# A change to a kernel

A Trainium2 kernel in raw Bass. Each change is traced through the code before it is run; then its result is given, and at the end why.

## The inputs

From the reference program:

~~~python
D_MODEL = 1024
BATCH = 1
SEQ = 256
DEPTH = 1
NSA_HEADS = 8
NSA_KV_GROUPS = 2
NSA_HPG = NSA_HEADS // NSA_KV_GROUPS
NSA_HEAD_DIM = 64
NSA_WIDTH = NSA_HEADS * NSA_HEAD_DIM
NSA_KV_WIDTH = NSA_KV_GROUPS * NSA_HEAD_DIM
CMP_BLK = 32
CMP_STRIDE = 16
CMP_HID = 256
SEL_BLK = 64
N_SEL = 16
WINDOW = 512
Q_BLK = 128
ROPE_THETA = 10000.0
GDN_HEADS = 4
GDN_HEAD_DIM = 128
GDN_WIDTH = GDN_HEADS * GDN_HEAD_DIM
CONV_K = 4
GDN_CHUNK = 64
MIX_WIDTH = NSA_WIDTH + GDN_WIDTH
IN_SPLITS = (NSA_WIDTH, 6 * NSA_KV_WIDTH, 3 * NSA_HEADS, 3 * GDN_WIDTH, GDN_WIDTH, GDN_HEADS, GDN_HEADS)
IN_COLS = NSA_WIDTH + 6 * NSA_KV_WIDTH + 3 * NSA_HEADS + 4 * GDN_WIDTH + 2 * GDN_HEADS
PEER_HEADS = 8
PEER_TOPK = 16
N_KEYS = 128
N_EXPERTS = N_KEYS * N_KEYS
PEER_DKEY = 256
PEER_TBLK = 128
NEG_INF = -1e30
FORCE = 1e4
kernel_name = 'hybrid_nsa_gdn_peer'
_drawn_inputs = setup_inputs
def setup_inputs(seed: int = 0) -> dict:
    key = jax.random.key(seed)
    ks = jax.random.split(key, 20)
    f32 = jnp.float32
    nrm = lambda k, shape, s: jax.random.normal(k, shape, f32) * s
    dt = jnp.exp(jax.random.uniform(ks[10], (DEPTH, GDN_HEADS), f32, math.log(1e-3), math.log(1e-1)))
    return {
        'x': nrm(ks[0], (BATCH, SEQ, D_MODEL), 1.0),
        'attn_norm': 1.0 + nrm(ks[1], (DEPTH, D_MODEL), 0.02),
        'w_in': nrm(ks[2], (DEPTH, D_MODEL, IN_COLS), D_MODEL ** -0.5),
        'nsa_q_gain': 1.0 + nrm(ks[3], (DEPTH, NSA_HEAD_DIM), 0.02),
        'nsa_k_gain': 1.0 + nrm(ks[4], (DEPTH, 3, NSA_HEAD_DIM), 0.02),
        'cmp_pos': nrm(ks[5], (DEPTH, 2, CMP_BLK, NSA_HEAD_DIM), 0.1),
        'cmp_w1': nrm(ks[6], (DEPTH, 2, CMP_BLK * NSA_HEAD_DIM, CMP_HID), (CMP_BLK * NSA_HEAD_DIM) ** -0.5),
        'cmp_w2': nrm(ks[7], (DEPTH, 2, CMP_HID, NSA_HEAD_DIM), CMP_HID ** -0.5),
        'gdn_conv': nrm(ks[8], (DEPTH, CONV_K, 3 * GDN_WIDTH), CONV_K ** -0.5),
        'gdn_a_log': jnp.log(jax.random.uniform(ks[9], (DEPTH, GDN_HEADS), f32, 1.0, 16.0)),
        'gdn_dt_bias': dt + jnp.log(-jnp.expm1(-dt)),
        'gdn_out_gain': 1.0 + nrm(ks[11], (DEPTH, GDN_HEAD_DIM), 0.02),
        'w_out': nrm(ks[12], (DEPTH, MIX_WIDTH, D_MODEL), MIX_WIDTH ** -0.5),
        'ffn_norm': 1.0 + nrm(ks[13], (DEPTH, D_MODEL), 0.02),
        'peer_w_query': nrm(ks[14], (DEPTH, D_MODEL, PEER_HEADS * PEER_DKEY), D_MODEL ** -0.5),
        'peer_subkeys': nrm(ks[15], (DEPTH, 2, N_KEYS, PEER_DKEY // 2), (PEER_DKEY // 2) ** -0.5),
        'peer_u': nrm(ks[16], (DEPTH, N_EXPERTS, D_MODEL), D_MODEL ** -0.5),
        'peer_v': nrm(ks[17], (DEPTH, N_EXPERTS, D_MODEL), 0.5),
    }
def setup_inputs(seed=0):
    import zlib
    import numpy as np
    out = dict(_drawn_inputs(seed))
    spreads = {}
    factors = {'nsa_q_gain': 4.114, 'nsa_k_gain': 4.711}
    for name, (base, spread) in spreads.items():
        noise = np.random.default_rng([zlib.crc32(name.encode()), seed]).standard_normal(out[name].shape)
        drawn = base * np.exp(spread * noise) if base else spread * noise
        out[name] = jnp.asarray(drawn.astype(out[name].dtype))
    for name, factor in factors.items():
        out[name] = (out[name] * factor).astype(out[name].dtype)
    return out
~~~

## The kernel

This version passes the check below. Parts that the changes do not touch are left out, as marked.

~~~python
import math
import numpy as np
import concourse.bass as bass
from concourse import mybir
from concourse.alu_op_type import AluOpType as ALU
from contextlib import ExitStack
F32 = mybir.dt.float32
F32R = mybir.dt.float32r
U32 = mybir.dt.uint32
BF16 = mybir.dt.bfloat16
ACT = mybir.ActivationFunctionType
AX = mybir.AxisListType
P = 128
D, S = 1024, 256
DC = D // P
NT = S // P
HEADS, GROUPS, DH = 8, 2, 64
CMP_BLK, CMP_STRIDE, CMP_HID = 32, 16, 256
NCMP = S // CMP_STRIDE - CMP_BLK // CMP_STRIDE + 1
NC16 = 16
THETA = 10000.0
GH, GD, CONV_K, CHUNK = 4, 128, 4, 64
GW = GH * GD
PH, TOPK, NKEYS = 8, 16, 128
NEG = -1e30
LOWEST = -3.0e38
EPS = 1e-6
SLOT = DC * 512
MISC = 2 * GROUPS * DH + 3 * HEADS + 2 * GH
LEVELS = 6
CONST = {}
def _layout(table, widths):
    at = 0
    for name, n in widths:
        table[name] = (at, at + n)
        at += n
    return at
NCONST = _layout(CONST, [("upper", P), ("nlower", P), ("strict", P), ("nm0", P), ("nm0t", P)]
# ... lines 39 to 41 left out
PARAM = {}
NPARAM = _layout(PARAM, [("gains", 12 * DH), ("kg0", DH), ("outg", GD), ("alog", GH), ("dtb", GH), ("conv", 12 * CONV_K), ("pos", 2 * CMP_BLK // 2), ("w2", 2 * 2 * DH)])
def constants():
    c = np.zeros((P, NCONST), np.float32)
    def put(name, a):
        lo, hi = CONST[name]
        c[:a.shape[0], lo:hi] = a.reshape(a.shape[0], -1)
# ... lines 49 to 70 left out
    def rope(pos):
        a = pos.astype(np.float32)[..., None] * inv
        return np.concatenate([np.cos(a)] * 2, -1), np.concatenate([-np.sin(a), np.sin(a)], -1)
    cos, sin = rope(t.T)
    put("cos", cos)
    put("sin", sin)
    cos, sin = rope(np.concatenate([ends, ends]))
# ... lines 78 to 82 left out
def keep_constants():
    c = np.zeros((P, 2 * P), np.float32)
    c[:, :P] = np.eye(P)
    c[:, P:] = np.arange(P)[None, :]
    return c
def units():
    out = [(0, br, h, 4) for br in range(2) for h in (0, 4)]
    return out + [(1, br, h, 2) for br in range(2) for h in range(0, 8, 2)]
UNITS = units()
def job_list():
    jobs = [("misc", 0), ("ssq",), ("misc", 1), ("rrow",), ("qkv", 0), ("qkv", 1), ("gcol",), ("qkv", 2), ("gb", 0),
            ("gb", 1), ("qkv", 3), ("l2", 0), ("l2", 1), ("l2b", 0), ("l2b", 1), ("qkv", 4), ("l2", 2), ("l2", 3),
            ("l2b", 2), ("l2b", 3), ("qkv", 5), ("kk", 0), ("kk", 1), ("qp", 0), ("at", 0), ("at", 1), ("qp", 1),
            ("kq", 0), ("kq", 1), ("kvp", 0), ("ktok", 0), ("ktok", 1), ("kvp", 1), ("vtok", 0), ("vtok", 1), ("zp", 0)]
    gdn = []
    for l in range(1, LEVELS):
        gdn += [[("w", l, 0), ("w", l, 1)], [("pa", l, 0), ("pb", l, 0), ("pa", l, 1), ("pb", l, 1)]]
    gdn += [[("u", 0), ("wt", 0), ("u", 1), ("wt", 1)], [("kv", 0)]]
    for c in range(1, 4):
        gdn += [[("vn", c)], [("o1", c)] + ([("kv", c)] if c < 3 else [])]
        if c % 2:
            gdn[-1] += [("o2", c // 2)]
    nsa = [("kvct", 0), ("kvct", 1), ("qt", 0), ("kt", 0), ("zp", 1), ("qt", 1), ("kt", 1)]
    nsa += [("h1", 0), ("h1", 1), ("c2k",), ("c2v",), ("s", 0), ("s", 1), ("kct",), ("sc", 0), ("sc", 1)]
    tail = []
    for u in range(len(UNITS) + 2):
        if u >= 2:
            tail.append(("o", u - 2))
        if u < len(UNITS):
            tail.append(("pt", u))
        if u + 2 < len(UNITS):
            tail.append(("s", u + 2))
        if u == 0:
            tail += [("pct", 0), ("pct", 1)]
        if u == 1:
            tail += [("oc", 0), ("oc", 1)]
    nsa += tail
    at = 0
    for i, g in enumerate(gdn):
        jobs += g
        until = len(nsa) * (i + 1) // len(gdn)
        jobs += nsa[at:until]
        at = until
    jobs += [("ot", T, hf) for T in range(NT) for hf in range(2)]
    jobs += [("y", T, hf) for T in range(NT) for hf in range(2)]
    jobs += [("xt", T, hf) for T in range(NT) for hf in range(2)]
    jobs += [("q", b) for b in range(2 * PH)]
    jobs += [("sk", T, b) for T in range(NT) for b in range(4)]
    return jobs
JOBS = job_list()
JOB = {j: n for n, j in enumerate(JOBS)}
BANKS = 8
TOPK_LINKS = 10
PARTS = 3
OH_TOKENS = 8
RSLOTS = 4
NBLK = NKEYS
Q = NBLK // 2 // RSLOTS
SPLIT = (512, 384, 384, 512)
G_BANK, A_BANK = 4, 6
SLOTS = 4
LOADS = [("misc", 1), ("qkv", 1), ("qkv", 3), ("qkv", 5), ("qp", 1), ("kvp", 1), ("zp", 1), ("h1", 0), ("h1", 1),
         ("y", 1, 0), ("y", 1, 1), ("q", 3), ("q", 7), ("q", 11), ("q", 15)]
def build(nc, dram, out_d):
# ... lines 147 to 149 left out
    with ctx:
        def sem(name):
            return ctx.enter_context(nc.semaphore(name))
        def sb(name, cols, dt=F32, where=None, parts=P):
            return (where or ctx).enter_context(nc.sbuf_tensor(name, [parts, cols], dt))
        X = sb("X", NT * D)[:, :].rearrange("p (t d) -> p t d", t=NT)
        KEEP = sb("KEEP", 2 * P)
        IDENT, IOTA = KEEP[:, 0:P], KEEP[:, P:2 * P]
        FFNG = sb("FFNG", DC)[:, :]
        MHALF = sb("MHALF", 1)[:, :]
        SUBK = sb("SUBK", 2 * P)[:, :].rearrange("p (h n) -> p h n", h=2)
        PS = ctx.enter_context(nc.psum_tensor("PS", [P, BANKS, 512], F32))
        early = ExitStack()
        W = sb("W", SLOTS * SLOT, where=early)
        ONES = sb("ONES", P, where=early)
        F_COLS = 34000
        FB = sb("FB", F_COLS, where=early)
        top = [0]
        def take(n, at=None):
            lo = top[0] if at is None else at
            if at is None:
                top[0] += n
                assert top[0] <= F_COLS, top[0]
            return FB[:, lo:lo + n]
        early.close()
        C = take(NCONST)
        PR = take(NPARAM)
        def const(name):
            return C[:, CONST[name][0]:CONST[name][1]]
        def param(name):
            return PR[:, PARAM[name][0]:PARAM[name][1]]
        XT_AT = top[0]
        XG = take(DC + DC * S)
        XT = XG[:, DC:].rearrange("p (c t) -> p c t", c=DC)
        HT = take(DC * S).rearrange("p (c t) -> p c t", c=DC)
        QP_AT = top[0]
        QPW = S + 4
        QP = take(12 * QPW).rearrange("p (b t) -> p b t", b=12)
        CV_AT = top[0]
        CV = take(12 * S).rearrange("p (b t) -> p b t", b=12)
        RN_AT = top[0]
        RN = take(8 * S).rearrange("p (b t) -> p b t", b=8)
        OC_AT = top[0]
        XR = take(NT * 8 * DH).rearrange("p (t h d) -> p t h d", t=NT, d=DH)
        KR = take(NT * 4 * 2 * DH).rearrange("p (t h r d) -> p t h r d", t=NT, r=2, d=DH)
        VSW = take(NT * 4 * DH).rearrange("p (t h d) -> p t h d", t=NT, d=DH)
        GAB = take(NT * 32).rearrange("p (t n) -> p t n", t=NT)
        SG = take(NT * 28).rearrange("p (t n) -> p t n", t=NT)
        Z = take(NT * GW).rearrange("p (t n) -> p t n", t=NT)
        def mat():
            return take(NT * GW).rearrange("p (t h n) -> p t h n", t=NT, h=GH)
        DL, DU, EG, AM, AT_, TI, TT, KBG, KD, VB = (mat() for _ in range(10))
        STATE = take(GW).rearrange("p (h n) -> p h n", h=GH)
        RSTD = take(S)
        TMP = take(1024)
        TMP2 = take(512)
        KCBD = take(64).rearrange("p (g r n) -> p g r n", g=2, r=2)
        HK = take(64).rearrange("p (c n) -> p c n", c=2)
        HV = take(256).rearrange("p (c g m n) -> p c g m n", c=2, g=2, m=4)
        PC = [take(128) for _ in range(2)]
        KC, KC2, KC3 = take(64), take(128), take(64)
        SQ = take(8 * S, at=XT_AT).rearrange("p (b t) -> p b t", b=8)
        XN = X[:, :, 0:768].rearrange("p t (h d) -> p t h d", d=DH)
        KCV = take(NT * 4 * 2 * DH, at=QP_AT).rearrange("p (t h r d) -> p t h r d", t=NT, r=2, d=DH)
        X2 = take(4 * S, at=XT_AT).rearrange("p (k t) -> p k t", k=4)
        YB = take(2 * 16 * 32, at=XT_AT + 4 * S).rearrange("p (k m g n) -> p k m g n", k=2, m=16, g=2)
        KZ = take(4 * 2 * S, at=CV_AT).rearrange("p (b g r t) -> p b g r t", b=2, g=2, r=2)
        QT = take(NT * 512, at=CV_AT + 8 * S).rearrange("p (a t) -> p a t", a=4)
        CT = [take(NT * GW, at=RN_AT + i * NT * GW).rearrange("p (t h n) -> p t h n", t=NT, h=GH) for i in range(2)]
        SM = [take(512, at=QP_AT + 512 * i) for i in range(2)]
        PT = [take(512, at=QP_AT + 1024 + 512 * i).rearrange("p (b t) -> p b t", b=4) for i in range(3)]
        VBD = take(512, at=QP_AT + 2560).rearrange("p (h d) -> p h d", h=HEADS)
        OC = take(NT * D, at=OC_AT).rearrange("p (t d) -> p t d", t=NT)
        OT = take(DC * S, at=XT_AT + 2048).rearrange("p (c t) -> p c t", c=DC)
        XNORM = take(NT * D, at=RN_AT).rearrange("p (t d) -> p t d", t=NT)
        WW, U, WT, OG, QD = AM, DL, AM, TI, EG
        PCT = take(256)
        SMA = take(320)
        sm_at = [0]
        def small(n):
            lo = sm_at[0]
            sm_at[0] += n
            assert sm_at[0] <= 320
            return SMA[:, lo:lo + n]
        rs12 = small(24).rearrange("p (t n) -> p t n", t=NT)
# ... lines 235 to 244 left out
        mx = small(8)
        nm = [small(4), small(4)]
        rs = small(48).rearrange("p (u n) -> p u n", u=12)
# ... lines 248 to 255 left out
        EPSC = small(1)
        GATED = sb("GATED", NKEYS * S)
        H2H, H2L = sb("H2H", DC * S, F32R), sb("H2L", DC * S, F32R)
        TABH, TABL = sb("TABH", 2 * D, F32R), sb("TABL", 2 * D, F32R)
        RING = sb("RING", RSLOTS * D)
        CFH, CFL = sb("CFH", 2 * S, F32R), sb("CFL", 2 * S, F32R)
        H2T = sb("H2T", DC * S)
        ROUTE = sb("ROUTE", 3 * S)
        ROUTE_T = sb("ROUTE_T", (2 + PARTS) * S)
        GPART = sb("GPART", S, BF16)
        TOK = sb("TOK", (2 + PARTS) * 16)[:, :].rearrange("p (c q) -> p c q", c=2 + PARTS)
        h2t_at = [0]
        def after_h2t(n):
            h2t_at[0] += n
            return H2T[:, h2t_at[0] - n:h2t_at[0]]
# ... lines 271 to 273 left out
        GREST = after_h2t(S)
        TOPT = 18432
        QRY = GATED[:, TOPT:TOPT + 16 * S].rearrange("p (b t) -> p b t", b=16)
        SCORES = GATED[:, TOPT + 16 * S:TOPT + 32 * S]
        kt_at = [TOPT + 32 * S]
        def ktake(n):
            kt_at[0] += n
            return GATED[:, kt_at[0] - n:kt_at[0]]
        KS = ktake(2 * NKEYS).rearrange("p (f n) -> p f n", f=2)
        KV_ = ktake(2 * TOPK).rearrange("p (f k) -> p f k", f=2)
        KI = ktake(2 * TOPK).bitcast(U32).rearrange("p (f k) -> p f k", f=2)
        KIF = ktake(2 * TOPK).rearrange("p (f k) -> p f k", f=2)
        CAND = ktake(TOPK * TOPK)
        POS = ktake(TOPK).bitcast(U32)
        POSF = ktake(2 * TOPK).rearrange("p (f k) -> p f k", f=2)
        POSU = ktake(2 * TOPK).bitcast(U32).rearrange("p (f k) -> p f k", f=2)
        EQ = ktake(2 * TOPK * TOPK).rearrange("p (f k a) -> p f k a", f=2, k=TOPK)
        RES = ktake(TOPK)
        GSUM = ktake(2 * PH)[:, :]
        CARRIER = ktake(4)
        params_in, consts_in, keep_in = sem("params_in"), sem("consts_in"), sem("keep_in")
        x_in, subk_in = sem("x_in"), sem("subk_in")
        xt_in, misc_in = [[sem(f"{name}_in{i}") for i in range(2)] for name in ("xt", "misc")]
        weights_in = [sem(f"weights_in{i}") for i in range(SLOTS)]
        ps_full = sem("ps_full")
# ... lines 299 to 315 left out
        route_t_in, h2_ready, h2h_ready, h2l_ready = sem("route_t_in"), sem("h2_ready"), sem("h2h_ready"), sem("h2l_ready")
        topk_link, tok_ready = sem("topk_link"), sem("tok_ready")
# ... lines 318 to 320 left out
        def view(t, offset, *dims):
            a = t[:, 0:1]
            return bass.AP(a.tensor, offset, [list(a.ap[0])] + [list(d) for d in dims])
        def query_weights(eng, n):
            load = 11 + n // 4
            eng.wait_ge(weights_in[load % SLOTS], 16 * (load // SLOTS + (load % SLOTS > 0)))
            return wslot(load).rearrange("p (c n) -> p c n", c=DC)[:, :, n % 4 * P:(n % 4 + 1) * P]
        def query_rest(engine, eng, n, lo, hi):
            w = query_weights(eng, n)
            eng.wait_ge(query_hi, n + 1)
            if n >= 2:
                full(eng, "q", n - 2)
            h, r = (t[:, n % 2 * D:(n % 2 + 1) * D].rearrange("p (c n) -> p c n", c=DC)[:, lo:hi] for t in (TABH, TABL))
            return engine.tensor_tensor(r, w[:, lo:hi], h.bitcast(F32), ALU.subtract)
        def table_rest(engine, k, lo, hi):
            h = k % 2 * D
            return engine.tensor_tensor(TABL[:, h + lo:h + hi], RING[:, k * D + lo:k * D + hi],
                                        TABH[:, h + lo:h + hi].bitcast(F32), ALU.subtract)
        def coef_rest(engine, b, k):
            cols = slice(k % 2 * S, (k % 2 + 1) * S)
            return engine.tensor_tensor(CFL[:, cols], view(GATED, (b - NBLK) * S, (1, S)), CFH[:, cols].bitcast(F32),
                                        ALU.subtract)
        def tile4(t, tile, hf):
            return t[:, :].rearrange("p (c t) -> p c t", c=DC)[:, 4 * hf:4 * hf + 4, tile * P:(tile + 1) * P]
        def phases(eng, step, finish=None):
            for ph in range(4):
                step(ph, 0)
                with eng.Fori(1, Q - 1) as m:
                    step(ph, m)
                step(ph, Q - 1)
                if finish:
                    finish(ph)
        def wait(eng, semaphore, value):
            if not isinstance(value, int) or value > 0:
                eng.wait_ge(semaphore, value)
        def full(eng, *job):
            eng.wait_ge(ps_full, JOB[job] + 1)
        def evacuated(eng, *job):
            n = JOB[job]
            eng.wait_ge(ps_free[n % BANKS], n // BANKS + 1)
        def bank(*job):
            return PS[:, JOB[job] % BANKS, :]
        def release(ins, *job):
            ins.then_inc(ps_free[JOB[job] % BANKS], 1)
        def wslot(n):
            return W[:, (n % SLOTS) * SLOT:(n % SLOTS + 1) * SLOT]
# ... lines 367 to 389 left out
            def table(t_d, i, k):
                a = t_d[0]
                sp.dma_start(RING[:, k * D:(k + 1) * D], bass.AP(a.tensor, i * (P * D), [[D, P], [1, D]]))\
                    .then_inc(table_in[k], 16)
            def step(ph, m):
                for k in range(RSLOTS):
                    b = 4 * m + 4 * Q * ph + k
                    wait(sp, tab_lo_dve, b - RSLOTS + 1)
                    wait(sp, tab_lo_pool, b - RSLOTS + 1)
                    table(u_d if ph < 2 else v_d, b - (0 if ph < 2 else NBLK), k)
# ... lines 400 to 406 left out
        def _(pool):
            g = nc.gpsimd
            count = [0]
            def link(ins):
                count[0] += 1
                ins.then_inc(pool_link, 1)
                pool.wait_ge(pool_link, count[0])
            def power(out, in_, shape):
                e = MHALF[0:shape[0], :]
                for _ in range(len(shape) - 2):
                    e = e.unsqueeze(1)
                return g.tensor_tensor(out, in_, e.to_broadcast(shape), ALU.pow)
# ... lines 419 to 426 left out
            for T in range(NT):
                pool.wait_ge(s["xq_mean"], T + 1)
                power(rs12[:, T], rs12[:, T], [P, 12]).then_inc(s["xq_rstd"], 1)
            evacuated(pool, "l2b", 3)
            pool.wait_ge(s["gls_ready"], 2 * NT)
# ... lines 432 to 453 left out
            def step(ph, m):
                for k in range(RSLOTS):
# ... lines 456 to 463 left out
                    if ph == 0 and k == 1:
                        pool.wait_ge(keys_ready, m + 1)
                        shape = [P, TOPK, TOPK]
                        g.tensor_tensor(CAND.rearrange("p (a b) -> p a b", a=TOPK), KV_[:, 0].unsqueeze(2).to_broadcast(shape),
                                        KV_[:, 1].unsqueeze(1).to_broadcast(shape), ALU.add).then_inc(cand_ready, 1)
            def place(m):
                pool.wait_ge(places_ready, m + 1)
                g.tensor_tensor(EQ, EQ, KIF.unsqueeze(2).to_broadcast([P, 2, TOPK, TOPK]), ALU.mult).then_inc(placed, 1)
            def finish(ph):
                if ph == 0:
                    place(Q - 1)
            phases(pool, step, finish)
        @block.tensor
        def _(pe):
            mm = nc.tensor.matmul
            def begin(*job):
                n = JOB[job]
                if n >= BANKS:
                    pe.wait_ge(ps_free[n % BANKS], n // BANKS)
                return bank(*job)
            def end(ins):
                ins.then_inc(ps_full, 1)
            def weights(n):
                pe.wait_ge(weights_in[n % SLOTS], 16 * (n // SLOTS + (n % SLOTS > 0)))
                return wslot(n)
            def products(out, k):
                hi, lo = (t[:, k * D:(k + 1) * D] for t in (TABH, TABL))
                for n, (w, h) in enumerate(((hi, H2H), (hi, H2L), (lo, H2H))):
                    for c in range(DC):
                        last = mm(out, w[:, c * P:(c + 1) * P], h[:, c * S:(c + 1) * S],
                                  start=n == 0 and c == 0, stop=n == 2 and c == DC - 1)
                return last
            def rows(job, b, lhs, w, lo, n):
                for c in range(DC):
                    last = mm(b[:, 0:n], lhs[:, c], w[:, c, lo:lo + n], start=c == 0, stop=c == DC - 1)
                end(last)
            def row(b, i, column):
                return mm(b[:, i * P:(i + 1) * P], column.to_broadcast([P, P]), IDENT, start=True, stop=True)
            def transposes(job, b, ins_, ident=IDENT):
                for i, a in enumerate(ins_):
                    last = nc.tensor.transpose(b[:, i * P:(i + 1) * P], a, ident)
                end(last)
            def run(job):
                kind, *a = job
                T = a[-1] if a else 0
# ... lines 509 to 695 left out
                elif kind == "pt":
                    pe.wait_ge(s["p_ready"], a[0] + 1)
                    transposes(job, b, [SM[a[0] % 2][:, i * P:(i + 1) * P] for i in range(4)])
# ... lines 699 to 708 left out
                elif kind == "ot":
                    t, hf = a
                    if hf == 0:
                        pe.wait_ge(s["oc_nsa"], len(UNITS))
                    else:
                        pe.wait_ge(s["oc_gdn"], t + 1)
# ... lines 715 to 725 left out
                elif kind == "q":
# ... lines 727 to 729 left out
                    pe.wait_ge(h2l_ready, 2 * NT)
                    end(products(b[:, 0:S], n % 2))
# ... lines 732 to 742 left out
            def gates(ph, m, k):
                g = m + Q * (ph - 1)
                pe.wait_ge(onehot_ready, 4 * g + k + 1)
                for idx in range(4 * k, 4 * k + 4):
                    if idx % 8 == 0:
                        wait(pe, gated, 2 * g - 1 + idx // 8)
                    q = idx % OH_TOKENS
                    for c in range(PARTS):
                        last = mm(PS[:, G_BANK + idx // 8, idx % 8 * 64:idx % 8 * 64 + 64], ONEHOT2[:, q], ONEHOT1[:, q, c],
                                  start=c == 0, stop=c == PARTS - 1)
                last.then_inc(gate_mm, 1)
# ... lines 754 to 778 left out
            def finish(ph):
                if ph == 0:
                    pe.wait_ge(route_ready, 1)
                    for c in range(3):
                        for t in range(NT):
                            i = c * NT + t
                            last = nc.tensor.transpose(PS[:, G_BANK + i // 4, i % 4 * P:(i % 4 + 1) * P],
                                                       ROUTE[:, i * P:(i + 1) * P], IDENT)
                    last.then_inc(route_t_in, 1)
            phases(pe, step, finish)
        @block.scalar
        def _(act):
            A = nc.scalar.activation
            def split_query(n):
                w = query_weights(act, n)
                if n < 2:
                    full(act, "ot", 1, 1)
                    act.wait_ge(s["oc_gdn"], NT)
                A(TABH[:, n % 2 * D:(n % 2 + 1) * D].rearrange("p (c n) -> p c n", c=DC), w, ACT.Copy).then_inc(query_hi, 1)
            def run(job):
                kind, *a = job
                T = a[-1] if a else 0
# ... lines 801 to 808 left out
                elif kind == "rrow":
                    act.wait_ge(s["softplus_in"], 1)
                    A(SG, GAB[:, :, 0:28], ACT.Exp, scale=-1.0).then_inc(s["exp_misc_done"], 1)
                    A(aexp, param("alog"), ACT.Exp).then_inc(s["exp_misc_done"], 1)
                    A(sp1, sp1, ACT.Exp, scale=-1.0).then_inc(s["softplus_exp"], 1)
                    act.wait_ge(s["softplus_exp"], 1)
                    A(sp1, sp1, ACT.Ln, bias=1.0).then_inc(s["softplus_ln"], 1)
                elif kind == "qkv":
                    n = a[0]
# ... lines 818 to 828 left out
                elif kind == "gcol":
                    evacuated(act, *job)
                    A(egs, gcs, ACT.Exp).then_inc(s["gcs_exp"], 1)
                elif kind == "gb":
                    full(act, *job)
                    A(EG[:, T], b.rearrange("p (h n) -> p h n", h=GH), ACT.Exp).then_inc(s["eg_exp"], 1)
                    for i, m in enumerate((DL, DU)):
                        act.wait_ge(s["darg_ready"], 2 * T + i + 1)
                        A(m[:, T], m[:, T], ACT.Exp).then_inc(s["dexp_done"], 1)
                elif kind == "zp":
                    full(act, *job)
# ... lines 840 to 871 left out
                elif kind == "s":
                    u = a[0]
                    t, br, h0, nh = UNITS[u]
                    nk = (t + 1) * P
                    act.wait_ge(s["sm_ready"], u + 1)
                    for i in range(nh):
                        v = SM[u % 2][:, i * nk:(i + 1) * nk]
                        last = A(v, v, ACT.Exp, bias=nm[u % 2][:, i:i + 1], scale=DH ** -0.5, accum_out=rs[:, u, i:i + 1])
                    last.then_inc(s["p_ready"], 1)
                elif kind == "sc":
                    act.wait_ge(s["scm_ready"], T + 1)
                    A(PC[T], PC[T], ACT.Exp, scale=DH ** -0.5).then_inc(s["pc_ready"], 1)
                elif kind == "ot":
                    full(act, *job)
# ... lines 886 to 888 left out
                elif kind == "y":
# ... lines 890 to 893 left out
                    A(XNORM[:, t, hf * 512:(hf + 1) * 512], X[:, t, hf * 512:(hf + 1) * 512], ACT.Square,
                      accum_out=xss[:, t, hf:hf + 1]).then_inc(s["x1_sq"], 1)
                elif kind == "xt":
                    evacuated(act, *job)
                    A(tile4(H2H, *a), tile4(H2T, *a), ACT.Copy).then_inc(h2h_ready, 1)
                elif kind == "q":
                    full(act, *job)
# ... lines 901 to 903 left out
                elif kind == "sk":
                    full(act, *job)
                    t, k = a
                    o = t * 16 * NKEYS + k * 512
                    release(A(SCORES[:, o:o + 512], b, ACT.Copy), *job)
            for job in JOBS:
                run(job)
            def gelu(b, k):
                act.wait_ge(blocks_done, b + 1)
                A(view(GATED, b * S, (1, S)), PS[:, A_BANK + k % 2, 0:S], ACT.Gelu_apprx_tanh).then_inc(gelu_done, 1)
            def coef_round(ph, b, k):
                if k == 0:
                    act.wait_ge(gated, 2 * Q * (ph - 1))
                A(CFH[:, k % 2 * S:(k % 2 + 1) * S], view(GATED, (b - NBLK) * S, (1, S)), ACT.Copy).then_inc(coef_hi, 1)
            def step(ph, m):
                for k in range(RSLOTS):
# ... lines 920 to 934 left out
            def finish(ph):
                if ph == 0:
                    act.wait_ge(route_exp_in, 1)
                    A(ROUTE[:, 2 * S:3 * S], ROUTE[:, 2 * S:3 * S], ACT.Exp).then_inc(route_exp, 1)
            phases(act, step, finish)
        @block.vector
        def _(dve):
            v = nc.vector
            count = [0]
            def link(ins):
                count[0] += 1
                ins.then_inc(dve_link, 1)
                dve.wait_ge(dve_link, count[0])
            def bc(a, axis, shape):
                return a.unsqueeze(axis).to_broadcast(shape)
            def heads(b, h):
                return b.rearrange("p (h n) -> p h n", h=h)
            def run(job):
                kind, *a = job
                T = a[-1] if a else 0
# ... lines 955 to 967 left out
                        release(v.tensor_scalar(GAB[:, t], m[:, 256:288], rcol[:, t:t + 1], None, ALU.mult), "misc", t)
# ... lines 969 to 1007 left out
                elif kind == "gb":
# ... lines 1009 to 1012 left out
                    src = TMP2.rearrange("p (h n) -> p h n", h=GH)
                    v.tensor_tensor(DL[:, T], src, bc(const("nlower"), 1, [P, GH, P]), ALU.mult).then_inc(s["darg_ready"], 1)
                    v.tensor_tensor(DU[:, T], src, bc(const("upper"), 1, [P, GH, P]), ALU.mult).then_inc(s["darg_ready"], 1)
                    for f in range(2):
                        v.tensor_copy(gls[:, T, f], EG[:, T, :, 64 * f + 63]).then_inc(s["gls_ready"], 1)
# ... lines 1018 to 1035 left out
                elif kind == "kvp":
# ... lines 1037 to 1044 left out
                    link(v.tensor_reduce(rs12[:, T], sq, AX.X, ALU.add))
                    v.tensor_scalar(rs12[:, T], rs12[:, T], 1.0 / DH, EPS, ALU.mult, ALU.add).then_inc(s["xq_mean"], 1)
                    dve.wait_ge(s["xq_rstd"], T + 1)
                    link(v.tensor_tensor(XN[:, T], XN[:, T], bc(rs12[:, T], 2, [P, 12, DH]), ALU.mult))
                    link(v.tensor_tensor(XN[:, T], XN[:, T], param("gains").rearrange("p (h d) -> p h d", d=DH), ALU.mult))
                    cos = const("cos").rearrange("p (t d) -> p t d", t=NT)[:, T]
                    sin = const("sin").rearrange("p (t d) -> p t d", t=NT)[:, T]
                    hd = DH // 2
                    v.tensor_tensor(XR[:, T], XN[:, T, 0:8], bc(cos, 1, [P, 8, DH]), ALU.mult)
                    kr = TMP2[:, 0:4 * DH].rearrange("p (h d) -> p h d", d=DH)
                    v.tensor_tensor(kr, XN[:, T, 8:12], bc(cos, 1, [P, 4, DH]), ALU.mult)
                    v.tensor_tensor(sq[:, :, 0:hd], XN[:, T, :, hd:DH], bc(sin[:, 0:hd], 1, [P, 12, hd]), ALU.mult)
                    link(v.tensor_tensor(sq[:, :, hd:DH], XN[:, T, :, 0:hd], bc(sin[:, hd:DH], 1, [P, 12, hd]), ALU.mult))
                    v.tensor_tensor(XR[:, T], XR[:, T], sq[:, 0:8], ALU.add).then_inc(s["xr_ready"], 1)
                    v.tensor_tensor(KR[:, T], bc(kr, 2, [P, 4, 2, DH]), bc(sq[:, 8:12], 2, [P, 4, 2, DH]), ALU.add)\
                        .then_inc(s["xr_ready"], 1)
                elif kind == "kk":
# ... lines 1062 to 1068 left out
                    link(v.tensor_tensor(TI[:, T], AM[:, T], bc(const("nm0"), 1, [P, GH, P]), ALU.mult))
                    v.tensor_tensor(TI[:, T], TI[:, T], bc(IDENT, 1, [P, GH, P]), ALU.add).then_inc(s["ti_init"], 1)
                elif kind == "kq":
                    full(dve, *job)
                    dve.wait_ge(s["dmask_done"], 2 * T + 2)
                    release(v.tensor_tensor(DU[:, T], heads(b, GH), DU[:, T], ALU.mult), *job)
                elif kind == "at":
                    evacuated(dve, *job)
                    link(v.tensor_tensor(TT[:, T], AT_[:, T], bc(const("nm0t"), 1, [P, GH, P]), ALU.mult))
                    v.tensor_tensor(TT[:, T], TT[:, T], bc(IDENT, 1, [P, GH, P]), ALU.add).then_inc(s["tt_init"], 1)
                elif kind == "ktok":
                    full(dve, *job)
                    v.tensor_tensor(KBG[:, T], heads(b, GH), bc(bg[:, T], 2, [P, GH, P]), ALU.mult)
                    release(v.tensor_tensor(KD[:, T], heads(b, GH), bc(egs[:, T, 4:8], 2, [P, GH, P]), ALU.mult), *job)
                elif kind == "vtok":
# ... lines 1084 to 1134 left out
                elif kind == "o2":
# ... lines 1136 to 1143 left out
                    link(v.tensor_reduce(gr[:, T], sq, AX.X, ALU.add))
                    v.tensor_scalar(gr[:, T], gr[:, T], 1.0 / GD, EPS, ALU.mult, ALU.add).then_inc(s["og_mean"], 1)
                    dve.wait_ge(s["og_rstd"], T + 1)
                    link(v.tensor_tensor(sq, OG[:, T], bc(gr[:, T], 2, [P, GH, GD]), ALU.mult))
# ... lines 1148 to 1150 left out
                elif kind == "c2k":
# ... lines 1152 to 1157 left out
                    link(v.tensor_reduce(kcs[0:32, :], k2, AX.X, ALU.add))
                    v.tensor_scalar(kcs[0:32, :], kcs[0:32, :], 1.0 / DH, EPS, ALU.mult, ALU.add).then_inc(s["kc_mean"], 1)
                    dve.wait_ge(s["kc_rstd"], 1)
                    link(v.scalar_tensor_tensor(k, k, kcs[0:32, :], param("kg0")[0:32, :], ALU.mult, ALU.mult))
# ... lines 1162 to 1167 left out
                    v.tensor_tensor(KC2[0:32, :].rearrange("p (r d) -> p r d", r=2), bc(k2, 1, [32, 2, DH]),
                                    bc(q, 1, [32, 2, DH]), ALU.add).then_inc(s["kcr_ready"], 1)
                elif kind == "kct":
                    full(dve, *job)
# ... lines 1172 to 1180 left out
                elif kind == "sc":
# ... lines 1182 to 1187 left out
                    link(v.tensor_reduce(mx, pc, AX.X, ALU.max))
                    v.tensor_tensor(pc, pc, bc(mx, 2, [P, HEADS, NC16]), ALU.subtract).then_inc(s["scm_ready"], 1)
                    dve.wait_ge(s["pc_ready"], T + 1)
                    link(v.tensor_reduce(cs[T], pc, AX.X, ALU.add))
# ... lines 1192 to 1194 left out
                elif kind == "oc":
                    full(dve, *job)
                    dve.wait_ge(s["xr_ready"], 4)
                    for t in range(NT):
                        evacuated(dve, "qt", t)
# ... lines 1200 to 1204 left out
                elif kind == "s":
# ... lines 1206 to 1209 left out
                    if u >= 2:
                        full(dve, "pt", u - 2)
                    sm = SM[u % 2].rearrange("p (h k) -> p h k", h=nh)
# ... lines 1213 to 1216 left out
                    v.tensor_scalar(nm[u % 2][:, 0:nh], mx[:, 0:nh], -DH ** -0.5, None, ALU.mult).then_inc(s["sm_ready"], 1)
                elif kind == "o":
# ... lines 1219 to 1229 left out
                    o = OC[:, t, h0 * DH:(h0 + nh) * DH]
                    v.tensor_tensor(o, o, TMP[:, 0:nh * DH], ALU.add).then_inc(s["oc_nsa"], 1)
                elif kind == "y":
                    t, hf = a
# ... lines 1234 to 1247 left out
                elif kind == "xt":
# ... lines 1249 to 1252 left out
                    if job == ("xt", 1, 1):
                        for t in range(NT):
                            for hf in range(2):
                                dve.wait_ge(h2h_ready, 2 * t + hf + 1)
                                v.tensor_tensor(tile4(H2L, t, hf), tile4(H2T, t, hf), tile4(H2H, t, hf).bitcast(F32),
                                                ALU.subtract).then_inc(h2l_ready, 1)
# ... lines 1259 to 1272 left out
                def mark(ins):
                    marked[0] += 1
                    ins.then_inc(topk_link, 1)
                def carry():
                    v.memset(CARRIER[:, carried[0] % 4:carried[0] % 4 + 1], 0.0)
                    carried[0] += 1
                def hold(by_carry=True):
                    dve.wait_ge(topk_link, TOPK_LINKS * m + marked[0])
                    if by_carry:
                        carry()
# ... lines 1283 to 1330 left out
            def compare():
                shape = [P, 2 * TOPK, TOPK]
                v.tensor_tensor(EQ.rearrange("p f k a -> p (f k) a"), bc(IOTA[:, 0:TOPK], 1, shape),
                                bc(POSF.rearrange("p f k -> p (f k)"), 2, shape), ALU.is_equal).then_inc(places_ready, 1)
            def collect(m):
                dve.wait_ge(placed, m + 1)
                return v.tensor_reduce(view(ROUTE, m * TOPK, (S, 2), (1, TOPK)), EQ, AX.X, ALU.add)
            def multiply(ph, m, bk):
                g = m + Q * (ph - 1)
                dve.wait_ge(gate_mm, 4 * g + 2 * bk + 2)
                o = view(GATED, (ph - 1) * 64 * S + m * 16 + 8 * bk, (S, 64), (1, 8))
                v.tensor_tensor(o, o, PS[:, G_BANK + bk, :].rearrange("p (t i) -> p i t", i=64), ALU.mult).then_inc(gated, 1)
            def onehots(ph, m, k):
                g = m + Q * (ph - 1)
                lo = (ph - 1) * 64
                wait(dve, onehot_ready, 4 * g + k)
                if k == 0:
                    v.tensor_copy(TOK, view(ROUTE_T, m * 16, (S, 2 + PARTS), (1, 16))).then_inc(tok_ready, 1)
                    dve.wait_ge(tok_ready, g + 1)
                wait(dve, gate_mm, 4 * g + k - 1)
                q, t = 4 * k % OH_TOKENS, slice(4 * k, 4 * k + 4)
                shape = [P, 4, 64]
                v.tensor_tensor(EQ1, bc(IOTA[:, lo:lo + 64], 1, shape), bc(TOK[:, 0, t], 2, shape), ALU.is_equal)\
                    .then_inc(eq1_ready, 1)
                shape = [P, 4, P]
                v.tensor_tensor(ONEHOT2[:, q:q + 4], bc(IOTA, 1, shape), bc(TOK[:, 1, t], 2, shape), ALU.is_equal)
                dve.wait_ge(eq1_ready, 4 * g + k + 1)
                shape = [P, 4, PARTS, 64]
                last = v.tensor_tensor(ONEHOT1[:, q:q + 4], bc(EQ1, 2, shape),
                                       bc(TOK[:, 2:2 + PARTS, t].rearrange("p c q -> p q c"), 3, shape), ALU.mult)
                last.then_inc(onehot_ready, 1)
# ... lines 1362 to 1384 left out
            def finish(ph):
                if ph in (1, 2):
                    multiply(ph, Q - 1, 1)
                if ph == 0:
# ... lines 1389 to 1393 left out
                    link(v.tensor_copy(GSUM, gv[:, :, 0]))
                    v.tensor_tensor(gv, gv, bc(GSUM, 2, shape), ALU.subtract).then_inc(route_exp_in, 1)
                    dve.wait_ge(route_exp, 1)
                    link(v.tensor_reduce(GSUM, gv, AX.X, ALU.add))
# ... lines 1398 to 1409 left out
            phases(dve, step, finish)
            dve.wait_ge(blocks_done, 2 * NBLK)
            for t in range(NT):
                for hf in range(2):
                    xv = X[:, t, hf * 512:(hf + 1) * 512]
                    v.tensor_tensor(xv, xv, PS[:, 2 * t + hf, :], ALU.add).then_inc(out_ready, 1)
    return
def prepare(inputs):
# ... lines 1418 to 1421 left out
    def kvcols(n):
        return w_in[:, kv0 + n * 128:kv0 + (n + 1) * 128]
# ... lines 1424 to 1427 left out
    def rows(a):
        return np.ascontiguousarray(a.reshape(-1, P, a.shape[1]).transpose(1, 0, 2).reshape(P, -1))
    misc = np.concatenate([kvcols(3), kvcols(5), w_in[:, g0:qkv0], w_in[:, a0 + GH:a0 + 2 * GH], w_in[:, a0:a0 + GH]], 1)
# ... lines 1431 to 1437 left out
    def put(name, a):
        lo, hi = PARAM[name]
        par[:, lo:hi] = a
    kg = i["nsa_k_gain"][0]
    put("gains", np.concatenate([np.tile(i["nsa_q_gain"][0], 8), np.tile(kg[1], 2), np.tile(kg[2], 2)])[None])
# ... lines 1443 to 1457 left out
def kernel(**inputs):
    import concourse.bacc as bacc
    from concourse.bass_utils import run_bass_kernel_spmd
    arrays = prepare(inputs)
    nc = bacc.Bacc("TRN2", target_bir_lowering=False, num_devices=1)
    d = {n: nc.dram_tensor("in_" + n, a.shape, F32, kind="ExternalInput").ap() for n, a in arrays.items()}
    out = nc.dram_tensor("out", (P, NT * D), F32, kind="ExternalOutput").ap()
    build(nc, d, out)
    r = run_bass_kernel_spmd(nc, [{"in_" + n: a for n, a in arrays.items()}], core_ids=[0])
    y = r.results[0]["out"]
    return y.reshape(P, NT, D).transpose(1, 0, 2).reshape(1, S, D)
~~~

## The check

Each version is built for the chip and then run in the instruction-level simulator with its race detector on. The run must end, and the outputs must be finite and agree with the reference within bounds. A version can fail by a data race, a semaphore race, a deadlock, NaN or inf, wrong values, a read of memory that it has not written, or a refusal by the build. The simulator fills memory that was never written with NaN and refuses most reads of bytes that still belong to an earlier tile.

## Change 1, to the kernel above

~~~diff
--- before.py
+++ after.py
@@ -90,10 +90,11 @@
     return out + [(1, br, h, 2) for br in range(2) for h in range(0, 8, 2)]
 UNITS = units()
 def job_list():
-    jobs = [("misc", 0), ("ssq",), ("misc", 1), ("rrow",), ("qkv", 0), ("qkv", 1), ("gcol",), ("qkv", 2), ("gb", 0),
-            ("gb", 1), ("qkv", 3), ("l2", 0), ("l2", 1), ("l2b", 0), ("l2b", 1), ("qkv", 4), ("l2", 2), ("l2", 3),
-            ("l2b", 2), ("l2b", 3), ("qkv", 5), ("kk", 0), ("kk", 1), ("qp", 0), ("at", 0), ("at", 1), ("qp", 1),
-            ("kq", 0), ("kq", 1), ("kvp", 0), ("ktok", 0), ("ktok", 1), ("kvp", 1), ("vtok", 0), ("vtok", 1), ("zp", 0)]
+    jobs = [("misc", 0), ("ssq",), ("misc", 1), ("rrow",), ("qkv", 0), ("qkv", 1), ("gcol",), ("qkv", 2), ("l2", 0),
+            ("gb", 0), ("qkv", 3), ("l2b", 0), ("l2", 1), ("gb", 1), ("qkv", 4), ("l2b", 1), ("l2", 2), ("qkv", 5),
+            ("l2b", 2), ("l2", 3), ("qp", 0), ("l2b", 3), ("kvp", 0), ("kk", 0), ("kk", 1), ("ktok", 0), ("qp", 1),
+            ("at", 0), ("at", 1), ("kvp", 1), ("kq", 0), ("kq", 1), ("ktok", 1), ("zp", 0), ("vtok", 0), ("vtok", 1),
+            ("zp", 1)]
     gdn = []
     for l in range(1, LEVELS):
         gdn += [[("w", l, 0), ("w", l, 1)], [("pa", l, 0), ("pb", l, 0), ("pa", l, 1), ("pb", l, 1)]]
@@ -102,16 +103,16 @@
         gdn += [[("vn", c)], [("o1", c)] + ([("kv", c)] if c < 3 else [])]
         if c % 2:
             gdn[-1] += [("o2", c // 2)]
-    nsa = [("kvct", 0), ("kvct", 1), ("qt", 0), ("kt", 0), ("zp", 1), ("qt", 1), ("kt", 1)]
-    nsa += [("h1", 0), ("h1", 1), ("c2k",), ("c2v",), ("s", 0), ("s", 1), ("kct",), ("sc", 0), ("sc", 1)]
+    nsa = [("kvct", 0), ("kvct", 1), ("qt", 0), ("kt", 0), ("qt", 1), ("kt", 1)]
+    nsa += [("h1", 0), ("h1", 1), ("c2k",), ("c2v",), ("s", 0), ("s", 1), ("kct",), ("s", 2), ("sc", 0), ("sc", 1)]
     tail = []
     for u in range(len(UNITS) + 2):
         if u >= 2:
             tail.append(("o", u - 2))
         if u < len(UNITS):
             tail.append(("pt", u))
-        if u + 2 < len(UNITS):
-            tail.append(("s", u + 2))
+        if u + 3 < len(UNITS):
+            tail.append(("s", u + 3))
         if u == 0:
             tail += [("pct", 0), ("pct", 1)]
         if u == 1:
@@ -124,8 +125,7 @@
         jobs += nsa[at:until]
         at = until
     jobs += [("ot", T, hf) for T in range(NT) for hf in range(2)]
-    jobs += [("y", T, hf) for T in range(NT) for hf in range(2)]
-    jobs += [("xt", T, hf) for T in range(NT) for hf in range(2)]
+    jobs += [("y", 0, 0), ("y", 0, 1), ("y", 1, 0), ("xt", 0, 0), ("xt", 0, 1), ("y", 1, 1), ("xt", 1, 0), ("xt", 1, 1)]
     jobs += [("q", b) for b in range(2 * PH)]
     jobs += [("sk", T, b) for T in range(NT) for b in range(4)]
     return jobs
@@ -216,7 +216,7 @@
         KZ = take(4 * 2 * S, at=CV_AT).rearrange("p (b g r t) -> p b g r t", b=2, g=2, r=2)
         QT = take(NT * 512, at=CV_AT + 8 * S).rearrange("p (a t) -> p a t", a=4)
         CT = [take(NT * GW, at=RN_AT + i * NT * GW).rearrange("p (t h n) -> p t h n", t=NT, h=GH) for i in range(2)]
-        SM = [take(512, at=QP_AT + 512 * i) for i in range(2)]
+        SM = [take(512, at=at) for at in (QP_AT, QP_AT + 512, XT_AT + 2 * DC * S - 512)]
         PT = [take(512, at=QP_AT + 1024 + 512 * i).rearrange("p (b t) -> p b t", b=4) for i in range(3)]
         VBD = take(512, at=QP_AT + 2560).rearrange("p (h d) -> p h d", h=HEADS)
         OC = take(NT * D, at=OC_AT).rearrange("p (t d) -> p t d", t=NT)
@@ -243,7 +243,7 @@
         sp1 = small(8).rearrange("p (t n) -> p t n", t=NT)
         sp2 = small(8).rearrange("p (t n) -> p t n", t=NT)
         mx = small(8)
-        nm = [small(4), small(4)]
+        nm = [small(4) for _ in range(3)]
         rs = small(48).rearrange("p (u n) -> p u n", u=12)
         rr = small(48).rearrange("p (u n) -> p u n", u=12)
         cs = [small(8), small(8)]
@@ -486,9 +486,11 @@
             def weights(n):
                 pe.wait_ge(weights_in[n % SLOTS], 16 * (n // SLOTS + (n % SLOTS > 0)))
                 return wslot(n)
-            def products(out, k):
+            def products(out, k, first=False):
                 hi, lo = (t[:, k * D:(k + 1) * D] for t in (TABH, TABL))
-                for n, (w, h) in enumerate(((hi, H2H), (hi, H2L), (lo, H2H))):
+                for n, (w, h) in enumerate(((hi, H2H), (lo, H2H), (hi, H2L))):
+                    if first and h is H2L:
+                        pe.wait_ge(h2l_ready, 2 * NT)
                     for c in range(DC):
                         last = mm(out, w[:, c * P:(c + 1) * P], h[:, c * S:(c + 1) * S],
                                   start=n == 0 and c == 0, stop=n == 2 and c == DC - 1)
@@ -695,7 +697,7 @@
                     end(last)
                 elif kind == "pt":
                     pe.wait_ge(s["p_ready"], a[0] + 1)
-                    transposes(job, b, [SM[a[0] % 2][:, i * P:(i + 1) * P] for i in range(4)])
+                    transposes(job, b, [SM[a[0] % 3][:, i * P:(i + 1) * P] for i in range(4)])
                 elif kind == "o":
                     u = a[0]
                     t, br, h0, nh = UNITS[u]
@@ -727,8 +729,8 @@
                     n = a[0]
                     pe.wait_ge(query_lo_dve, n + 1)
                     pe.wait_ge(query_lo_pool, n + 1)
-                    pe.wait_ge(h2l_ready, 2 * NT)
-                    end(products(b[:, 0:S], n % 2))
+                    pe.wait_ge(h2h_ready, 2 * NT)
+                    end(products(b[:, 0:S], n % 2, first=n == 0))
                 elif kind == "sk":
                     t, k = a
                     pe.wait_ge(subk_in, 32)
@@ -875,8 +877,8 @@
                     nk = (t + 1) * P
                     act.wait_ge(s["sm_ready"], u + 1)
                     for i in range(nh):
-                        v = SM[u % 2][:, i * nk:(i + 1) * nk]
-                        last = A(v, v, ACT.Exp, bias=nm[u % 2][:, i:i + 1], scale=DH ** -0.5, accum_out=rs[:, u, i:i + 1])
+                        v = SM[u % 3][:, i * nk:(i + 1) * nk]
+                        last = A(v, v, ACT.Exp, bias=nm[u % 3][:, i:i + 1], scale=DH ** -0.5, accum_out=rs[:, u, i:i + 1])
                     last.then_inc(s["p_ready"], 1)
                 elif kind == "sc":
                     act.wait_ge(s["scm_ready"], T + 1)
@@ -901,11 +903,6 @@
                     if a[0] + 2 < 2 * PH:
                         split_query(a[0] + 2)
                     release(A(QRY[:, a[0]], b[:, 0:S], ACT.Copy), *job)
-                elif kind == "sk":
-                    full(act, *job)
-                    t, k = a
-                    o = t * 16 * NKEYS + k * 512
-                    release(A(SCORES[:, o:o + 512], b, ACT.Copy), *job)
             for job in JOBS:
                 run(job)
             def gelu(b, k):
@@ -949,6 +946,22 @@
                 return a.unsqueeze(axis).to_broadcast(shape)
             def heads(b, h):
                 return b.rearrange("p (h n) -> p h n", h=h)
+            def rotate(T):
+                dve.wait_ge(s["xq_rstd"], T + 1)
+                link(v.tensor_tensor(XN[:, T], XN[:, T], bc(rs12[:, T], 2, [P, 12, DH]), ALU.mult))
+                link(v.tensor_tensor(XN[:, T], XN[:, T], param("gains").rearrange("p (h d) -> p h d", d=DH), ALU.mult))
+                sq = TMP[:, 0:768].rearrange("p (h d) -> p h d", d=DH)
+                cos = const("cos").rearrange("p (t d) -> p t d", t=NT)[:, T]
+                sin = const("sin").rearrange("p (t d) -> p t d", t=NT)[:, T]
+                hd = DH // 2
+                v.tensor_tensor(XR[:, T], XN[:, T, 0:8], bc(cos, 1, [P, 8, DH]), ALU.mult)
+                kr = TMP2[:, 0:4 * DH].rearrange("p (h d) -> p h d", d=DH)
+                v.tensor_tensor(kr, XN[:, T, 8:12], bc(cos, 1, [P, 4, DH]), ALU.mult)
+                v.tensor_tensor(sq[:, :, 0:hd], XN[:, T, :, hd:DH], bc(sin[:, 0:hd], 1, [P, 12, hd]), ALU.mult)
+                link(v.tensor_tensor(sq[:, :, hd:DH], XN[:, T, :, 0:hd], bc(sin[:, hd:DH], 1, [P, 12, hd]), ALU.mult))
+                v.tensor_tensor(XR[:, T], XR[:, T], sq[:, 0:8], ALU.add).then_inc(s["xr_ready"], 1)
+                v.tensor_tensor(KR[:, T], bc(kr, 2, [P, 4, 2, DH]), bc(sq[:, 8:12], 2, [P, 4, 2, DH]), ALU.add)\
+                    .then_inc(s["xr_ready"], 1)
             def run(job):
                 kind, *a = job
                 T = a[-1] if a else 0
@@ -1044,20 +1057,6 @@
                     link(v.tensor_tensor(sq, XN[:, T], XN[:, T], ALU.mult))
                     link(v.tensor_reduce(rs12[:, T], sq, AX.X, ALU.add))
                     v.tensor_scalar(rs12[:, T], rs12[:, T], 1.0 / DH, EPS, ALU.mult, ALU.add).then_inc(s["xq_mean"], 1)
-                    dve.wait_ge(s["xq_rstd"], T + 1)
-                    link(v.tensor_tensor(XN[:, T], XN[:, T], bc(rs12[:, T], 2, [P, 12, DH]), ALU.mult))
-                    link(v.tensor_tensor(XN[:, T], XN[:, T], param("gains").rearrange("p (h d) -> p h d", d=DH), ALU.mult))
-                    cos = const("cos").rearrange("p (t d) -> p t d", t=NT)[:, T]
-                    sin = const("sin").rearrange("p (t d) -> p t d", t=NT)[:, T]
-                    hd = DH // 2
-                    v.tensor_tensor(XR[:, T], XN[:, T, 0:8], bc(cos, 1, [P, 8, DH]), ALU.mult)
-                    kr = TMP2[:, 0:4 * DH].rearrange("p (h d) -> p h d", d=DH)
-                    v.tensor_tensor(kr, XN[:, T, 8:12], bc(cos, 1, [P, 4, DH]), ALU.mult)
-                    v.tensor_tensor(sq[:, :, 0:hd], XN[:, T, :, hd:DH], bc(sin[:, 0:hd], 1, [P, 12, hd]), ALU.mult)
-                    link(v.tensor_tensor(sq[:, :, hd:DH], XN[:, T, :, 0:hd], bc(sin[:, hd:DH], 1, [P, 12, hd]), ALU.mult))
-                    v.tensor_tensor(XR[:, T], XR[:, T], sq[:, 0:8], ALU.add).then_inc(s["xr_ready"], 1)
-                    v.tensor_tensor(KR[:, T], bc(kr, 2, [P, 4, 2, DH]), bc(sq[:, 8:12], 2, [P, 4, 2, DH]), ALU.add)\
-                        .then_inc(s["xr_ready"], 1)
                 elif kind == "kk":
                     full(dve, *job)
                     dve.wait_ge(s["dmask_done"], 2 * T + 1)
@@ -1080,6 +1079,7 @@
                     full(dve, *job)
                     v.tensor_tensor(KBG[:, T], heads(b, GH), bc(bg[:, T], 2, [P, GH, P]), ALU.mult)
                     release(v.tensor_tensor(KD[:, T], heads(b, GH), bc(egs[:, T, 4:8], 2, [P, GH, P]), ALU.mult), *job)
+                    rotate(T)
                 elif kind == "vtok":
                     full(dve, *job)
                     release(v.tensor_tensor(VB[:, T], heads(b, GH), bc(SG[:, T, 24:28], 2, [P, GH, P]), ALU.mult), *job)
@@ -1207,14 +1207,16 @@
                     t, br, h0, nh = UNITS[u]
                     nk = (t + 1) * P
                     full(dve, *job)
-                    if u >= 2:
-                        full(dve, "pt", u - 2)
-                    sm = SM[u % 2].rearrange("p (h k) -> p h k", h=nh)
+                    if u >= 3:
+                        full(dve, "pt", u - 3)
+                    if u == 2:
+                        full(dve, "zp", 1)
+                    sm = SM[u % 3].rearrange("p (h k) -> p h k", h=nh)
                     neg = const("negc").rearrange("p (t k) -> p t k", t=NT)[:, t, 0:nk]
                     release(v.tensor_tensor(sm, b.rearrange("p (h k) -> p h k", h=nh), bc(neg, 1, [P, nh, nk]), ALU.add), *job)
                     evacuated(dve, *job)
                     link(v.tensor_reduce(mx[:, 0:nh], sm, AX.X, ALU.max))
-                    v.tensor_scalar(nm[u % 2][:, 0:nh], mx[:, 0:nh], -DH ** -0.5, None, ALU.mult).then_inc(s["sm_ready"], 1)
+                    v.tensor_scalar(nm[u % 3][:, 0:nh], mx[:, 0:nh], -DH ** -0.5, None, ALU.mult).then_inc(s["sm_ready"], 1)
                 elif kind == "o":
                     u = a[0]
                     t, br, h0, nh = UNITS[u]
@@ -1250,12 +1252,16 @@
                     dve.wait_ge(subk_in, 32)
                     gain = bc(FFNG[:, 4 * a[1]:4 * a[1] + 4], 2, [P, 4, P])
                     release(v.tensor_tensor(tile4(H2T, *a), b.rearrange("p (c n) -> p c n", c=4), gain, ALU.mult), *job)
-                    if job == ("xt", 1, 1):
-                        for t in range(NT):
-                            for hf in range(2):
-                                dve.wait_ge(h2h_ready, 2 * t + hf + 1)
-                                v.tensor_tensor(tile4(H2L, t, hf), tile4(H2T, t, hf), tile4(H2H, t, hf).bitcast(F32),
-                                                ALU.subtract).then_inc(h2l_ready, 1)
+                    if a[1] == 1:
+                        for hf in range(2):
+                            dve.wait_ge(h2h_ready, 2 * a[0] + hf + 1)
+                            v.tensor_tensor(tile4(H2L, a[0], hf), tile4(H2T, a[0], hf), tile4(H2H, a[0], hf).bitcast(F32),
+                                            ALU.subtract).then_inc(h2l_ready, 1)
+                elif kind == "sk":
+                    full(dve, *job)
+                    t, k = a
+                    o = t * 16 * NKEYS + k * 512
+                    release(v.tensor_copy(SCORES[:, o:o + 512], b), *job)
                 elif kind == "q" and a[0] >= 2:
                     query_rest(v, dve, a[0], 0, DC // 2).then_inc(query_lo_dve, 1)
             v.memset(ONES[:, :], 1.0).then_inc(s["ones_ready"], 1)
@@ -1407,6 +1413,9 @@
                         if c < PARTS - 1:
                             link(v.tensor_tensor(GREST, GREST, part, ALU.subtract))
                     onehots(1, 0, 0)
+            for t in range(NT):
+                for k in range(4):
+                    evacuated(dve, "sk", t, k)
             phases(dve, step, finish)
             dve.wait_ge(blocks_done, 2 * NBLK)
             for t in range(NT):
~~~

### Trace

**1. Hunks.**
- `job_list` head: 36 jobs become 37. `l2`/`l2b` interleave with `qkv`, `kvp` and `ktok` move up, and `zp 1` joins the head. Banks and `JOB` indices shift.
- `nsa`/tail: `zp 1` leaves, `("s", 2)` moves before `sc`, and the tail issues `s(u+3)`.
- `y`/`xt` are interleaved.
- `SM` gets a third buffer at `XT_AT + 2*DC*S - 512`, and `nm` a third entry (4 more columns of `SMA`).
- `products` has a new term order and a late `h2l_ready` wait. `q` waits on `h2h_ready`.
- `pt` and `s` use modulo 3.
- `sk` evacuation moves from ACT to DVE.
- `rotate(T)` leaves `kvp` and runs after `ktok`.
- `H2L` is formed per tile.
- DVE waits for all `sk` before `phases`.

**2. Is the job count kept, with no duplicate?** The head gains `zp 1` and `nsa` loses it. `nsa` gains `s 2`, and the tail starts at `s 3` (u=0, 3 < 12) and ends at `s 11` (u=8). The total is unchanged and every key occurs once. `begin` waits `ps_free[n % 8] >= n // 8`, so each bank use follows the release of job n-8. Releases stay one per job. For `sk`, the ACT release is removed and one DVE release is added.

**3. Weight slots.** `LOADS[n]` names the last PE job on load n. New indices: misc 1 = 2, qkv 1 = 5, qkv 3 = 10, qkv 5 = 17, qp 1 = 26, kvp 1 = 29, zp 1 = 36, then `h1`. They ascend, and each is still the last of its kind. `y 1 0` precedes `y 1 1`, so loads 9 and 10 keep their ends too. The SP lines that use the list are left out, but its meaning is preserved.

**4. Does `SM[2]` hit live data?** XG takes 8+2048 columns, so HT is XT_AT+2056..4104. `SM[2]` is 3584..4096, inside HT. SQ, X2 and YB end at or before 2048. The HT readers are projections, and the last in job order is `zp 1`. The first writer of `SM[2]` is `s 2`, with `full(dve, "zp", 1)`. The Trainium skill's TensorE page says matmuls complete in program order, so this one count covers all earlier HT reads.

**5. OT (2048..4096) overlaps `SM[2]`.** The last use is u=11 (11 % 3 = 2): its PE read is `pt 11`. An `ot` evacuation starts with `full(act, *job)` for a later PE job, so it follows that read. Ordered.

**6. Rotation of SM and nm.** At u=3, DVE does `full(dve, "pt", 0)` and then writes SM[0]. `pt 0` waited `p_ready >= 1`, which follows the last exp of unit 0; ACT is strict FIFO per the Trainium skill, so nm[0] has been read too. Middle, u=7: waits pt 4, writes slot 1. Last, u=11: waits pt 8, writes slot 2. In the tail, `pt(u)` is issued before `s(u+3)`, so no wait points forward. PT[3] and the `o(u-2)`, `pt(u)` order are unchanged.

**7. `s 2` before `sc`.** ACT and DVE both see s 0, s 1, kct, s 2, sc 0. DVE in `sc` waits `pc_ready`, and ACT reaches `sc` after exp of unit 2, whose `sm_ready` DVE gave earlier. `mx` is rewritten only by DVE, and DVE's wait `evacuated(dve, *job)` stands between the instruction that consumed it and the next reduce into `mx`. No cycle.

**8. `rotate`.** Pool gives `xq_rstd` T+1 after `xq_mean` T+1, given in `kvp T`. `kvp 0` (22) precedes `ktok 0` (25), and `kvp 1` (29) precedes `ktok 1` (32). Pool then waits `evacuated(pool, "l2b", 3)`, index 21, already behind. Does a DVE wait before kvp need Pool work placed after this loop? `kk` and `kq` wait `dmask_done`, and both came before `kvp 0` in the passing order, so its producer is not behind `xq_mean`. TMP holds the squares in `kvp` and is rewritten whole (0:768) in `rotate`; its RAW pairs keep their `link`s. XN and rs12 are per T. TMP2 `kr` is written and read within the call, with the same link between. `xr_ready` still counts 2 per T in order.

**9. Moved `kvp 0` and KCV.** KCV (1024 columns at QP_AT) covers QP blocks 0 to 3 (0..1040), the first convolution blocks, long before index 22. The code that reads QP and writes KCV is left out.

**10. `l2` interleaving.** SQ has 8 blocks; if `l2 j` takes 2j and 2j+1, they come from `qkv j`, and each `l2 j` follows `qkv j`. Should unseen Pool code handle `l2` in pairs, `l2b 0` before `l2 1` would hang. Those lines are left out; nothing printed shows pairing.

**11. `y`/`xt`.** `xt 0 *` now precedes `y 1 1`. Tile 0 needs only `y 0 *`; whether its XNORM is made per tile is in left-out lines. Aliases: from the start of W, GATED is 0..32768, H2H 32768..34816, H2L 34816..36864, H2T 46080..48128, while FB starts at 16512. With XT_AT at most 3936 (from F_COLS), OT ends at FB column 8032 at most; H2H starts at FB column 16256, beyond OT, which `y 1 1` reads. H2T lies in FB columns 29568..31616, over STATE/TMP territory, which the printed `y` lines do not use.

**12. H2L per tile.** `xt 0 1` waits `h2h_ready` 1 and 2; `xt 1 1` waits 3 and 4. ACT copies after `evacuated`, which DVE has already released, so no cycle arises. Four increments total match `2 * NT`. `h2h_ready` also follows the H2T writes, closing the RAW.

**13. `products`.** The order is hi·H2H, lo·H2H, hi·H2L. `start` is only at n=0, c=0 and `stop` at n=2, c=7, in one bank. `h is H2L` compares the same object. q 0 waits `h2h_ready` 4, then `h2l_ready` 4 before the third term. Later products follow on the in-order PE. The fp32 sum merely changes order.

**14. `sk` on DVE.** A VectorE copy from a PSUM fp32 bank is legal. SCORES is read by top-k on DVE, and the Trainium skill's VectorE page warns that same-engine RAW needs a semaphore. The eight `evacuated(dve, "sk", t, k)` waits before `phases` are those. ACT loses its `full(sk)`; its last is `full(act, "q", 15)`, which covers PE reads of TABH/TABL before new splits. `gelu` waits `blocks_done`, posted by PE after its `sk` jobs. GATED blocks over W are safe, since all splits precede `q 15`.

**15. `SMA`.** It grows by 4 columns; the sum cannot be formed, and the growth is small.

**16. Weighing.** No printed line shows a fault. The residual risk is a cycle in left-out Pool `l2` or `y` code, or a scratch alias there. The riskiest new access is `SM[2]` over HT, closed by `full(dve, "zp", 1)`. The forecast is a pass.

Verdict before the run: it passes the check (chance of passing: 77 in 100).

### Result

The version passed the check.

## Why change 1 passed

A near version failed with a data race:

~~~text
RaceCondition: Single-core race (core 0)
READ(GATED) without proper synchronization with prior op WRITE(GATED) which is DVE instruction #362, but this READ is only synchronized with DVE instructions through #361.
Prior Instruction I-5397 : DVE TensorCopy wait:S[ps_full]>=164 out=[dt.float32@GATED_set+22528:[[32768, 128], [1, 512]]] in=[dt.float32@PS_set+1536:[[4096, 128], [1, 512]]]  update:S[ps_free3]++1
Current Instruction I-5414 : DVE TensorCopy out=[dt.float32@GATED_set+26624:[[32768, 128], [1, 256]]] in=[dt.float32@GATED_set+22528:[[32768, 128], [1, 256]]]  update:S[topk_link]++1
  Fil
~~~

From that version to this one:

~~~diff
--- before.py
+++ after.py
@@ -1414,4 +1414,7 @@
                             link(v.tensor_tensor(GREST, GREST, part, ALU.subtract))
                     onehots(1, 0, 0)
+            for t in range(NT):
+                for k in range(4):
+                    evacuated(dve, "sk", t, k)
             phases(dve, step, finish)
             dve.wait_ge(blocks_done, 2 * NBLK)
~~~

The easiest place to break is the move of the `sk` evacuation from ACT to DVE. `release(v.tensor_copy(SCORES[:, o:o + 512], b), *job)` now writes SCORES on the engine that later reads it in top-k. `evacuated(dve, "sk", t, k)` for all eight pairs, before `phases(dve, step, finish)`, makes DVE wait for each copy's `ps_free` increment.

The near version lacks only those three lines. Its message names the pair. I-5397 copies PS at 1536 (bank 3) to GATED+22528, which is `TOPT + 16 * S`, the start of SCORES, and increments `ps_free3`. I-5414 reads 256 columns there into GATED+26624, which is KS. It is synchronised only through DVE #361, while the writer is #362. Queue order on VectorE does not count as order. That rule comes from the message, and the Trainium skill's VectorE page agrees: the DRAIN does not make a same-engine read-after-write safe. What ordered the ACT copies before top-k in the earlier kernel is in left-out lines.

The third score buffer is kept by `full(dve, "zp", 1)` and `full(dve, "pt", u - 3)`; the late `h2l_ready` wait guards H2L. Removing any of those was not run.

On a chip. No chip run of this version is shown, and a pass in the simulator leaves that open.

The trace in hindsight. The forecast was right. Step 14 decided it: it named the same-engine hazard on SCORES and the eight waits that close it. Step 16 gave the riskiest access to SM[2] instead, which the code also closes.

False in step 1: "`kvp` and `ktok` move up". `ktok 1` goes from index 31 to 32; `kvp 0`, `kvp 1` and `ktok 0` do move up.

Steps 8, 9, 10 and 11 leaned on left-out lines: the `dmask_done` producer, the KCV writer, the `l2` pairing and the `y` scratch. Step 11 never compared XNORM with H2H. The pass settles these for the simulator only.

To carry over. When a PSUM evacuation moves onto the engine that later reads its output from SBUF, check that this engine has a wait that covers the copy, or an explicit drain, before the first read. Queue order on VectorE does not give that order.
